# A change to a kernel

A Trainium2 kernel in Tile. Each change is traced through the code before it is run; then its result is given, and at the end why.

## The inputs

From the reference program:

~~~python
D_MODEL = 2048
BATCH = 1
SEQ = 256
DEPTH = 1
RET_HEADS = 8
RET_QK_DIM = 128
RET_V_DIM = 256
RET_CHUNK = 128
RET_ROPE_BASE = 10000.0
SWA_Q_HEADS = 32
SWA_KV_HEADS = 8
SWA_HEAD_DIM = 64
SWA_WINDOW = 128
SWA_BLOCK = 128
D_FF = 5632
NORM_EPS = 1e-6
NEG_INF = -1e30
RET_QK_W = RET_HEADS * RET_QK_DIM
RET_V_W = RET_HEADS * RET_V_DIM
SWA_Q_W = SWA_Q_HEADS * SWA_HEAD_DIM
SWA_KV_W = SWA_KV_HEADS * SWA_HEAD_DIM
IN_SIZES = [RET_QK_W, RET_QK_W, RET_V_W, RET_V_W, SWA_Q_W, SWA_KV_W, SWA_KV_W, D_MODEL, D_MODEL]
IN_WIDTH = sum(IN_SIZES)
IN_SPLITS = [int(v) for v in np.cumsum(IN_SIZES)[:-1]]
N_MOD = 9
kernel_name = 'hybrid_retention_swa_macaron_adaln'
_drawn_inputs = setup_inputs
def setup_inputs(seed: int = 0) -> dict:
    key = jax.random.key(seed)
    ks = jax.random.split(key, 18)
    f32 = jnp.float32
    D = D_MODEL
    def nrm(k, shape, scale):
        return jax.random.normal(k, shape, f32) * scale
    return {
        'x': nrm(ks[0], (BATCH, SEQ, D), 1.0),
        'c': nrm(ks[1], (BATCH, D), 1.0),
        'w_ada': nrm(ks[2], (DEPTH, D, N_MOD * D), 0.5 * D ** -0.5),
        'b_ada': nrm(ks[3], (DEPTH, N_MOD * D), 0.01),
        'norm_ffn1': 1.0 + nrm(ks[4], (DEPTH, D), 0.02),
        'w_ffn1_gu': nrm(ks[5], (DEPTH, D, 2 * D_FF), D ** -0.5),
        'w_ffn1_down': nrm(ks[6], (DEPTH, D_FF, D), D_FF ** -0.5),
        'norm_mix': 1.0 + nrm(ks[7], (DEPTH, D), 0.02),
        'w_in': nrm(ks[8], (DEPTH, D, IN_WIDTH), D ** -0.5),
        'w_ret_branch': nrm(ks[9], (DEPTH, RET_V_W, D), RET_V_W ** -0.5),
        'w_swa_branch': nrm(ks[10], (DEPTH, SWA_Q_W, D), SWA_Q_W ** -0.5),
        'w_out': nrm(ks[11], (DEPTH, D, D), D ** -0.5),
        'sinks': nrm(ks[12], (DEPTH, SWA_Q_HEADS), 1.0),
        'norm_ffn2': 1.0 + nrm(ks[13], (DEPTH, D), 0.02),
        'w_ffn2_gu': nrm(ks[14], (DEPTH, D, 2 * D_FF), D ** -0.5),
        'w_ffn2_down': nrm(ks[15], (DEPTH, D_FF, D), D_FF ** -0.5),
        'norm_final': 1.0 + nrm(ks[16], (D,), 0.02),
    }
def setup_inputs(seed=0):
    import zlib
    import numpy as np
    out = dict(_drawn_inputs(seed))
    spreads = {}
    factors = {'b_ada': 6.85,
     'norm_ffn1': 8.0,
     'norm_mix': 8.0,
     'sinks': 64.0,
     'norm_ffn2': 21.86,
     'norm_final': 8.57}
    for name, (base, spread) in spreads.items():
        noise = np.random.default_rng([zlib.crc32(name.encode()), seed]).standard_normal(out[name].shape)
        drawn = base * np.exp(spread * noise) if base else spread * noise
        out[name] = __import__('jax').numpy.asarray(drawn.astype(out[name].dtype))
    for name, factor in factors.items():
        out[name] = (out[name] * factor).astype(out[name].dtype)
    return out
~~~

## The kernel

This version passes the check below. Parts that the changes do not touch are left out, as marked.

~~~python
from contextlib import ExitStack
import numpy as np
import concourse.bass as bass
import concourse.tile as tile
from concourse import mybir
from concourse._compat import with_exitstack
F32 = mybir.dt.float32
F32R = mybir.dt.float32r
U16 = mybir.dt.uint16
AF = mybir.ActivationFunctionType
ALU = mybir.AluOpType
AX = mybir.AxisListType
PSUM = bass.MemoryType.PSUM
P = 128
S = 256
D = 2048
DFF = 5632
NT = S // P
KD = D // P
KF = DFF // P
CH = 512
KB = 4
EPS = 1e-6
RAWS = 4
EARLY = 8
RH, RDK, RDV = 8, 128, 256
QH, KVH, HD = 32, 8, 64
O_RQ, O_RK, O_RV, O_RG = 0, 1024, 2048, 4096
O_SQ, O_SK, O_SV, O_GR, O_GS = 6144, 8192, 8704, 9216, 11264
C_ID = 0
C_COS = C_ID + P
C_SIN = C_COS + NT * 64
C_MASK = C_SIN + NT * 64
C_DEC = C_MASK + 3 * P
C_END = C_DEC + RH * 2 * P
def constants():
# ... lines 37 to 44 left out
    before = np.where(i[None, :] > i[:, None], 0.0, -1e30).astype(f)
# ... lines 46 to 52 left out
    return np.ascontiguousarray(
        np.concatenate(
# ... lines 55 to 62 left out
            ],
            axis=1,
        ).astype(f)
    )
@with_exitstack
def layer_kernel(
# ... lines 69 to 73 left out
    b_ada,
    norm_ffn1,
    w_ffn1_gu,
    w_ffn1_down,
    norm_mix,
    w_in,
    w_ret_branch,
    w_swa_branch,
    w_out,
    sinks,
    norm_ffn2,
    w_ffn2_gu,
    w_ffn2_down,
    norm_final,
    consts,
    out,
):
    nc = tc.nc
    ctx.enter_context(tc.manual_schedule(engines={mybir.EngineType.SP}))
    b_ada = b_ada[0]
    one = ctx.enter_context(tc.tile_pool(name="one", bufs=1))
    raws = ctx.enter_context(tc.tile_pool(name="raws", bufs=RAWS))
    wsp = ctx.enter_context(tc.tile_pool(name="wsp", bufs=3))
    asp = ctx.enter_context(tc.tile_pool(name="asp", bufs=2))
    slots = ctx.enter_context(tc.tile_pool(name="slots", bufs=4))
    tmp = ctx.enter_context(tc.tile_pool(name="tmp", bufs=5))
    flat = ctx.enter_context(tc.tile_pool(name="flat", bufs=3))
    back = ctx.enter_context(tc.tile_pool(name="back", bufs=4))
    two = ctx.enter_context(tc.tile_pool(name="two", bufs=2))
    psa = ctx.enter_context(tc.tile_pool(name="psa", bufs=4, space=PSUM))
    psm = ctx.enter_context(tc.tile_pool(name="psm", bufs=2, space=PSUM))
    psd = ctx.enter_context(tc.tile_pool(name="psd", bufs=2, space=PSUM))
    uid = [0]
    def nm(s):
        uid[0] += 1
        return f"{s}_{uid[0]}"
    def acc_bank():
        return psa.tile([P, CH], F32, tag="acc", name=nm("pa"))
    def bank():
        return psm.tile([P, CH], F32, tag="ps", name=nm("ps"))
    def side_bank():
        return psd.tile([P, CH], F32, tag="pd", name=nm("pd"))
    def t512():
        return tmp.tile([P, CH], F32, tag="t512", name=nm("t"))
    def a512():
        return t512()
    def slot():
        return slots.tile([P, KD * S], F32, tag="slot", name=nm("slot"))
    def small(n, tag):
        return two.tile([P, n], F32, tag=tag, name=nm(tag))
    small_c = one.tile([P, C_DEC], F32, tag="small_c", name="small_c")
    ident = small_c[:, C_ID : C_ID + P]
    c_row = one.tile([P, D], F32, tag="row", name="c_row")[0:1, :]
    nc.sync.dma_start(c_row, c)
    b_rows = b_ada.rearrange("(k p) -> k p", p=P)
    rows = t512()
    def small_loads():
        nc.sync.dma_start(ident, consts[:, C_ID : C_ID + P])
        for i, src in enumerate((norm_ffn1, norm_mix, norm_ffn2)):
            nc.sync.dma_start(
                rows[i * KD : (i + 1) * KD, :P], src[0].rearrange("(k p) -> k p", p=P)
            )
        nc.sync.dma_start(rows[:, P : 2 * P], b_rows[:P])
        nc.sync.dma_start(rows[: 9 * KD - P, 2 * P : 3 * P], b_rows[P:])
    x_sb = one.tile([P, NT, D], F32, tag="x", name="x_sb")
    eps = one.tile([P, 1], F32, tag="eps", name="eps")
    nc.vector.memset(eps, EPS)
    ones = t512()[0:1, :P]
    nc.vector.memset(ones, 1.0)
    sink_b = one.tile([P, QH], F32, tag="sink", name="sink_b")
    cact = one.tile([P, D], F32, tag="cact", name="cact")
    for j in range(D // CH):
        pt = acc_bank()
        nc.tensor.matmul(pt, ones, c_row[:, j * CH : (j + 1) * CH], start=True, stop=True)
        nc.scalar.activation(cact[:, j * CH : (j + 1) * CH], pt, AF.Silu)
    gains = one.tile([P, 3, KD], F32, tag="gains", name="gains")
    bcols = one.tile([P, 9, KD], F32, tag="bcols", name="bcols")
    def columns_in():
        pt = bank()
        nc.tensor.transpose(pt[:, : 3 * KD], rows[: 3 * KD, :P], ident[: 3 * KD, : 3 * KD])
        nc.tensor.transpose(pt[:, P : 2 * P], rows[:, P : 2 * P], ident)
        nc.tensor.transpose(
            pt[:, 2 * P : P + 9 * KD],
            rows[: 9 * KD - P, 2 * P : 3 * P],
            ident[: 9 * KD - P, : 9 * KD - P],
        )
        nc.vector.tensor_copy(gains.rearrange("p g k -> p (g k)"), pt[:, : 3 * KD])
        nc.vector.tensor_copy(bcols.rearrange("p m k -> p (m k)"), pt[:, P : P + 9 * KD])
        for m in (1, 4, 7):
            nc.vector.tensor_scalar_add(bcols[:, m, :], bcols[:, m, :], 1.0)
    modc = one.tile([P, 9, KD], F32, tag="modc", name="modc")
    AQ = 4
    def ada_load(m, k, w, loads=1):
        src = w_ada[(m * KD + k) * P : (m * KD + k + 1) * P, :]
        for i in range(loads):
            at = slice(i * D // loads, (i + 1) * D // loads)
            nc.sync.dma_start(w[:, at], src[:, at])
    def ada_pass(k, w, sums, q, passes=AQ):
        at = slice(q * D // passes, (q + 1) * D // passes)
        nc.vector.tensor_tensor_reduce(
            out=w[:, at],
            in0=w[:, at],
            in1=cact[:, at],
            scale=1.0,
            scalar=0.0,
            op0=ALU.mult,
            op1=ALU.add,
            accum_out=sums[:, k, q : q + 1],
        )
    def ada_sums():
        return two.tile([P, KD, AQ], F32, tag="sums", name=nm("sums"))
    def ada_end(m, ks, sums, i=None, passes=AQ):
        dest = modc[:, m, ks]
        nc.vector.tensor_reduce(out=dest, in_=sums[:, ks, :passes], axis=AX.X, op=ALU.add)
        nc.vector.tensor_add(dest, dest, bcols[:, m, ks])
        if i is not None:
            nc.vector.tensor_mul(dest, dest, gains[:, i, ks])
    def raw_row():
        raw = raws.tile([P, KB, CH], F32, tag="raw", name=nm("raw"))
        return raw.rearrange("p k n -> p (k n)")
    def two_rows(both=None):
        both = slot() if both is None else both
        turn = [both[:, :D], both[:, D:]]
        def place():
            turn.append(turn.pop(0))
            return turn[-1]
        return place
    def conditioning(outputs, place, behind):
        tiles = [(m, k) for m, _, _ in outputs for k in range(KD)]
        held = {}
        step = 0
        for m, gain, row in outputs:
            sums = ada_sums()
            for k in range(KD):
                for q in range(AQ):
                    for i in range(step // AQ, min((step + pace["ahead"]) // AQ + 1, len(tiles))):
                        if i not in held:
                            held[i] = place()
                            ada_load(*tiles[i], held[i])
                    if behind is not None and step < 2 * AQ:
                        with tc.issue_after(behind.ins):
                            ada_pass(k, held[step // AQ], sums, q)
                    else:
                        ada_pass(k, held[step // AQ], sums, q)
                    step += 1
                    if k == KD - 1 and q == AQ - 1:
                        ada_end(m, slice(0, KD), sums, gain)
                        if row is not None:
                            gate_out(m, row)
                    yield
    def gate_out(m, row):
        ps = bank()
        nc.tensor.transpose(ps[:KD, :P], modc[:, m, :], ident)
        flat = t512()[:KD, :P]
        nc.scalar.mul(flat, ps[:KD, :P], row)
        nc.gpsimd.dma_start(gate_d[m // 3].rearrange("(k p) -> k p", p=P), flat)
    def gate_row():
        return one.tile([P, D], F32, tag="row", name=nm("row"))
    gate_d = [tc.dram_tile([D], F32, name=f"gate_d{i}") for i in range(3)]
    def gate_load(row, m):
        return nc.gpsimd.dma_start(row, gate_d[m // 3][None, :].broadcast_to([P, D]))
    pace = {"steps": iter(()), "rate": 0.0, "due": 0.0, "behind": None}
    def set_pace(outputs, halves, place, ahead):
        assert next(pace["steps"], None) is None
        pace["steps"] = conditioning(outputs, place, pace["behind"])
        pace["rate"] = len(outputs) * KD * AQ / halves
        pace["due"] = 0.0
        pace["ahead"] = ahead
    def tick():
        pace["due"] += pace["rate"]
        while pace["due"] >= 1.0:
            pace["due"] -= 1.0
            next(pace["steps"], None)
    turns = []
    def turn_step():
        for one_turn in list(turns):
            if next(one_turn, turns) is turns:
                turns.remove(one_turn)
    def soon(one_turn):
        next(one_turn)
        turns.append(one_turn)
    side = []
    def step():
        while side:
            try:
                next(side[0])
                break
            except StopIteration:
                side.pop(0)
    def load(w, kb, c0):
        raw = raws.tile([P, KB, CH], F32, tag="raw", name=nm("raw"))
        nc.sync.dma_start(raw, w[c0 // CH, :, kb * KB : (kb + 1) * KB, :])
        return raw
    def products(banks, ah, al, wh, wl, starts, ends, halves=range(NT)):
        n = ah.shape[1]
        for j in range(n):
# ... lines 270 to 281 left out
    def split(pool, tag, src, n, hi_engine="act"):
        k = src.shape[1]
        hi = pool.tile([P, 2, n], F32R, tag=tag + "h", name=nm(tag + "h"))[:, :k, :]
        lo = pool.tile([P, 2, n], F32R, tag=tag + "l", name=nm(tag + "l"))[:, :k, :]
        cast.append(nc.scalar.copy(hi, src).ins)
        del cast[:-1]
        low.append(nc.vector.tensor_sub(lo, src, hi.bitcast(F32)).ins)
        del low[:-1]
        return hi, lo
    cast, low, newest = [], [], []
    def pair_tile():
        return asp.tile([P, 2, CH], F32, tag="a", name=nm("a"))
    class Held:
        def __init__(self):
            self.hi = one.tile([P, KD, S], F32R, tag="hh", name=nm("hh"))
            self.lo = one.tile([P, KD, S], F32R, tag="hl", name=nm("hl"))
        def pair(self, k2):
            return self.hi[:, 2 * k2 : 2 * k2 + 2, :], self.lo[:, 2 * k2 : 2 * k2 + 2, :]
    class Whole:
        def __init__(self, tiles):
            self.tiles = tiles
        def pair(self, k2, home=None):
            t = self.tiles[k2 * 2 // KD]
            j = (2 * k2) % KD
            v = t.rearrange("p (k s) -> p k s", s=S)[:, j : j + 2, :]
            if home is None:
                both = pair_tile()
                home = [both[:, i].bitcast(F32R) for i in range(2)]
            hi, lo = (one_half.rearrange("p (k s) -> p k s", k=2) for one_half in home)
            nc.scalar.copy(hi, v)
            nc.vector.tensor_sub(lo, v, hi.bitcast(F32))
            return hi, lo
    def gemm_part(act, w, col0s, banks, kb, KT, ahead=None):
        pairs = [act.pair(kb * 2 + h) for h in range(2)]
        for i, c0 in enumerate(col0s):
# ... lines 317 to 327 left out
            turn_step()
    def gemm(act, w, col0s, KT=KD, ahead=None):
        banks = [[acc_bank() for _ in range(NT)] for _ in col0s]
        for kb in range(KT // KB):
            gemm_part(act, w, col0s, banks, kb, KT, None if kb else ahead)
            step()
        return banks
    def home_tile():
        return slots.tile([P, 2, KD * P], F32R, tag="slot", name=nm("home"))
    def views_of(home):
        return [home[:, i].rearrange("p (k n) -> p k n", n=CH) for i in range(2)]
    def home_views():
        return views_of(home_tile())
    def at_first_use(make):
        made = []
        def get():
            if not made:
                made.append(make())
            return made[0]
        return get
    def weight(w, kb, c0, home=None):
        raw = load(w, kb, c0)
        def part(h):
            src = raw[:, 2 * h : 2 * h + 2, :]
            if home is None:
                return split(wsp, "w", src, CH)
            hi, lo = (home[i][:, 2 * h : 2 * h + 2, :] for i in range(2))
            nc.scalar.copy(hi, src)
            nc.vector.tensor_sub(lo, src, hi.bitcast(F32))
            return hi, lo
        return part
    def weight_by_parts(w, kb, c0, home=None):
        raw = load(w, kb, c0)
        made = {}
        def high(h):
            if home is None:
                made[h] = [
                    wsp.tile([P, 2, CH], F32R, tag=tag, name=nm(tag)) for tag in ("wh", "wl")
                ]
            else:
                views = home()
                made[h] = [view[:, 2 * h : 2 * h + 2, :] for view in views]
            nc.scalar.copy(made[h][0], raw[:, 2 * h : 2 * h + 2, :])
        def low(h):
            hi, lo = made[h]
            pace["behind"] = nc.vector.tensor_sub(
                lo, raw[:, 2 * h : 2 * h + 2, :], hi.bitcast(F32)
            )
        return high, low, made
    def transpose_to(dest, src_of, n, ps=None):
        ps = ps or bank()
        for j in range(n):
            nc.tensor.transpose(ps[:, j * P : (j + 1) * P], src_of(j), ident)
        nc.any.tensor_copy(dest, ps[:, : n * P])
    def words(t):
        return t.bitcast(U16).rearrange("p (n i) -> p n i", i=2)
    def turn_by_dma(dest, src, pool=flat, tag="flat"):
        held = {}
        def apart():
            planes = pool.tile([P, CH], F32, tag=tag, name=nm("flat"))
            planes = planes.bitcast(U16).rearrange("p (i n) -> p i n", i=2)
            with tc.issue_after(cast[-1]):
                for i in range(2):
                    nc.scalar.copy(planes[:, i, :], words(src)[:, :, i])
            held["planes"] = planes
        def turn():
            turned = back.tile([P, 2, KB, P], U16, tag="back", name=nm("back"))
            nc.sync.dma_start_transpose(
                turned.rearrange("p i k n -> p (i k) n"),
                held["planes"].rearrange("p i n -> p (i n)"),
            )
            held["turned"] = turned
        into = dest.bitcast(U16).rearrange("p k (s i) -> p k s i", i=2)
        def together():
            with tc.issue_after(cast[-1]):
                for i in range(2):
                    nc.scalar.copy(into[:, :, :, i], held["turned"][:, i])
        return apart, turn, together
    def rsqrt(v, n):
        r = small(n, f"rs{n}")
        q = small(n, f"rq{n}")
        nc.scalar.activation(r, v, AF.Sqrt)
        nc.vector.reciprocal(r, r)
        nc.vector.tensor_mul(q, r, r)
        nc.vector.tensor_mul(q, q, v)
        nc.vector.tensor_scalar(
            out=q, in0=q, scalar1=-0.5, scalar2=1.5, op0=ALU.mult, op1=ALU.add
        )
        nc.vector.tensor_mul(r, r, q)
        return r
    def flat_tile():
        return flat.tile([P, CH], F32, tag="flat", name=nm("flat"))
    def square_sum(dest, src, unread=side_bank):
        nc.scalar.activation(unread(), src, AF.Square, accum_out=dest)
    def root_table():
        nc.scalar.activation(small(1, "root"), eps, AF.Abs_reciprocal_sqrt)
    def mean_of_three(ssq, t):
        b = small(1, "base")
        nc.vector.tensor_reduce(
            out=b, in_=ssq[:, t * 4 : t * 4 + 3], axis=AX.X, op=ALU.add
        )
        nc.vector.tensor_scalar(
            out=b, in0=b, scalar1=1.0 / D, scalar2=EPS, op0=ALU.mult, op1=ALU.add
        )
        return b
    HALF = -0.5
    class Root:
        def __init__(self, ssq, t):
            self.base = mean_of_three(ssq, t)
            self.last = ssq[:, t * 4 + 3 : t * 4 + 4]
            self.r, self.v, self.q = (small(1, tag) for tag in ("rs1", "var", "rq1"))
        def root(self):
            nc.scalar.activation(
                self.r, self.last, AF.Abs_reciprocal_sqrt, bias=self.base, scale=1.0 / D
            )
        def mean(self):
            nc.vector.tensor_scalar(
                out=self.v, in0=self.last, scalar1=1.0 / D, scalar2=self.base,
                op0=ALU.mult, op1=ALU.add,
            )
        def near(self):
            nc.vector.scalar_tensor_tensor(
                out=self.q, in0=self.v, scalar=self.r, in1=self.r, op0=ALU.mult, op1=ALU.mult
            )
        def nearer(self):
            nc.vector.scalar_tensor_tensor(
                out=self.r, in0=self.q, scalar=-3.0, in1=self.r, op0=ALU.add, op1=ALU.mult
            )
        def all(self):
            for piece in (self.root, self.mean, self.near, self.nearer):
                piece()
            return self.r
    def modulated(held, k, src, m_shift, act=False):
        h = t512()[:, :S]
        scale = modc[:, m_shift + 1, k : k + 1]
        shift = modc[:, m_shift, k : k + 1]
        if act:
            nc.scalar.activation(h, src, AF.Identity, bias=shift, scale=scale)
        else:
            nc.vector.tensor_scalar(
                out=h, in0=src, scalar1=scale, scalar2=shift, op0=ALU.mult, op1=ALU.add
            )
        nc.scalar.copy(held.hi[:, k, :], h)
        nc.vector.tensor_sub(held.lo[:, k, :], h, held.hi[:, k, :].bitcast(F32))
    def add_gated(bank, t, c0, gate, ssq):
        y = t512()
        xs = x_sb[:, t, c0 : c0 + CH]
        nc.vector.tensor_mul(y, bank, gate[:, c0 : c0 + CH])
        nc.vector.tensor_add(xs, xs, y)
        ci = c0 // CH
        square_sum(ssq[:, t * 4 + ci : t * 4 + ci + 1], xs)
    def later(work, then=None, quick=False):
        (a0, t0, m0), (a1, t1, m1) = work
        order = [a0, a1, None, None, None, t0, t1, None, m0]
        for f in order[:7] + order[7 + quick :]:
            yield
            if f is not None:
                f()
        m1()
        if then is not None:
            then()
    def later_by_pairs(work):
        for apart, _, _ in work:
            apart()
        for _ in range(5):
            yield
        for a in range(0, len(work), 2):
            for which in (1, 2):
                yield
                for parts in work[a : a + 2]:
                    parts[which]()
    def later_by_three(work):
        (a0, t0, m0), (a1, t1, m1), (a2, t2, m2), (a3, t3, m3) = work
        yield
        for fs in (
            (a0,), (a1,), (a2,), (), (t0, t1), (t2,), (a3,), (m0,), (m1,), (m2,), (), (t3,),
            (), (m3,),
        ):
            for f in fs:
                f()
            yield
    def later_at_once(work):
        for which, steps in enumerate((4, 1, 0)):
            for parts in work:
                parts[which]()
            for _ in range(steps):
                yield
    def swiglu_up(banks_g, banks_u, tiles, ci, parts=None, by_dma=False):
        k0 = ci * KB
        dest = tiles[k0 // KD].rearrange("p (k s) -> p k s", s=S)
        kk = k0 % KD
        work = []
        for t in range(NT):
            s = t512()
            g, u = banks_g[t], banks_u[t]
            if parts is not None:
                nc.vector.tensor_add(s, g, parts[0][t])
                nc.vector.tensor_add(parts[1][t], u, parts[1][t])
# ... lines 526 to 536 left out
        if work:
            turns.append(later(work))
    def ffn_up(held, w, tiles, first, bg=None, turned=(), ahead=None):
        for ci in range(first, DFF // CH):
            bg = bg or gemm(held, w, [ci * CH])[0]
            bu = gemm(held, w, [DFF + ci * CH], ahead=ahead)[0]
            swiglu_up(bg, bu, tiles, ci, by_dma=ci in turned)
            bg = ahead = None
    ORDERED = {mybir.EngineType.PE, mybir.EngineType.DVE, mybir.EngineType.Activation}
    def spare_of(held):
        return [
            t[:, KD // 2 :, :].rearrange("p (k a) s -> p k (a s)", a=2)
            for t in (held.hi, held.lo)
        ]
    def down_product(act, w, gate, KT, spare, before, after):
        ssq = small(NT * 4, "ssq")
        banks = gemm(act, w, [0, CH], KT=KT)
# ... lines 554 to 557 left out
        banks = [[acc_bank() for _ in range(NT)] for _ in c0s]
# ... lines 559 to 561 left out
        with tc.manual_schedule(engines=ORDERED):
# ... lines 563 to 565 left out
            def place(kb, h):
                if kb >= a:
                    halves = home[:, (kb - a) * 2 + h].rearrange("p (i n) -> p i n", i=2)
                    return [halves[:, i] for i in range(2)]
                if kb == a - 1:
                    return None
                return [back.tile([P, CH], F32R, tag="back", name=nm("back")) for _ in range(2)]
# ... lines 573 to 585 left out
            steps = [step for kb in (a - 2, a, a - 1, b) for step in late[kb]]
            def last(t, which):
                for kb, h, (wh, wl) in which:
                    products(
                        banks[1], *pairs[kb][h], wh, wl, kb + h == 0, kb == b and h == 1, [t]
                    )
# ... lines 592 to 597 left out
            def gated(t):
                y[t] = t512()
                nc.vector.tensor_mul(y[t], banks[1][t], gate[:, c0 : c0 + CH])
            def added(t):
                xs = x_sb[:, t, c0 : c0 + CH]
                nc.vector.tensor_add(xs, xs, y[t])
            def squared(t):
                square_sum(
                    ssq[:, t * 4 + 3 : t * 4 + 4], x_sb[:, t, c0 : c0 + CH], flat_tile
                )
# ... lines 608 to 612 left out
    ORDER = """
# ... lines 614 to 621 left out
    ON_ACT = (2, 3, 3, 3, 2, 3, 3, 3)
    def into_norm(m_shift, w, c0, c1):
        held = Held()
        banks = []
        ahead = {}
        parts = {}
        def before():
            wt = weight(w, 0, c0, home_views())
            for h in range(2):
                parts[0, h] = wt(h)
        def after(roots, adding, tail):
# ... lines 633 to 638 left out
            def norm(t, kb):
                xn[t, kb] = flat_tile()
                xs = x_sb[:, t, kb * CH : (kb + 1) * CH]
                nc.vector.tensor_scalar(
                    out=xn[t, kb], in0=xs, scalar1=roots[t].r, scalar2=HALF,
                    op0=ALU.mult, op1=ALU.mult,
                )
            def turn(t, kb):
                ps[t, kb] = bank(), side_bank()
                for j in range(KB):
                    js = slice(j * P, (j + 1) * P)
                    to = ps[t, kb][j >= ON_ACT[t * 4 + kb]]
                    nc.tensor.transpose(to[:, js], xn[t, kb][:, js], ident)
            def mods(t, kb, on_act):
                if (t, kb) not in hs:
                    hs[t, kb] = t512()
# ... lines 655 to 671 left out
            def of_held(t, kb):
                ks, ts = slice(kb * KB, (kb + 1) * KB), slice(t * P, (t + 1) * P)
                h4 = hs[t, kb].rearrange("p (k s) -> p k s", s=P)
                return h4, held.hi[:, ks, ts], held.lo[:, ks, ts]
            def high(t, kb):
                h4, hi, _ = of_held(t, kb)
                nc.scalar.copy(hi, h4)
            def low(t, kb):
                h4, hi, lo = of_held(t, kb)
                nc.vector.tensor_sub(lo, h4, hi.bitcast(F32))
            def head(t, kb, h):
                if not banks:
                    banks.extend(acc_bank() for _ in range(NT))
                k2 = kb * 2 + h
                products(
                    banks, *held.pair(k2), *parts[kb, h], k2 == 0, 2 * k2 + 2 == KD, [t]
                )
            whole = {"mul": gated, "add": added, "sq": squared, "tail": lambda i: tail[i]()}
            whole.update({"rs": lambda t: roots[t].root(), "v": lambda t: roots[t].mean()})
            whole.update({"q": lambda t: roots[t].near(), "r": lambda t: roots[t].nearer()})
            block = {"n": norm, "t": turn, "h": high, "l": low, "p": head}
            block["ma"] = lambda t, kb: mods(t, kb, True)
            block["md"] = lambda t, kb: mods(t, kb, False)
            for word in ORDER:
                name = word.rstrip("0123456789")
                if word[0] in "wx":
                    of, h, low_part = word[:-2], int(word[-2]), word[-1] == "d"
                    wide[of][low_part](h)
                    if low_part and of != "x":
                        parts[int(of[1]), h] = wide[of][2][h]
                elif name in whole:
                    whole[name](int(word[len(name) :]))
                else:
                    block[name](*map(int, word[len(name) :]))
            ahead.update(wide["x"][2])
        return held, banks, ahead, before, after
    gu, dn = w_ffn1_gu[0], w_ffn1_down[0]
    held = Held()
    part = [slot() for _ in range(3)]
    tiles = [slot(), part[0]]
    ring = [tiles[0][:, :D], tiles[0][:, D:]]
    beside = [pair_tile() for _ in range(2)]
    behind = [[back.tile([P, CH], F32, tag="back", name=nm("back")) for _ in range(NT)] for _ in range(2)]
    def part_of(n):
        if n < 2:
            return behind[n]
        if n >= 14:
            return [beside[n - 14][:, t, :] for t in range(NT)]
        at = ((n - 2) % 4) * NT * CH
        return [part[(n - 2) // 4][:, at + t * CH : at + (t + 1) * CH] for t in range(NT)]
    early = [ada_sums() for _ in range(2)]
    passes = 2
    rows_of = {}
    def place(m, k):
        if k < 1:
            rows_of[m, k] = raw_row()
        else:
            ring.append(ring.pop(0))
            rows_of[m, k] = ring[-1]
        ada_load(m, k, rows_of[m, k], 2 if k < 2 else 1)
    place(1, 0)
    for t in range(NT):
        nc.sync.dma_start(x_sb[:, t, :], x[0, t * P : (t + 1) * P, :])
    small_loads()
    place(0, 0)
    place(1, 1)
    place(0, 1)
    columns_in()
    def group(ks):
        for k in ks:
            for m in (1, 0):
                if (m, k) not in rows_of:
                    place(m, k)
                for q in range(passes):
                    ada_pass(k, rows_of[m, k], early[m], q, passes)
                if ks[0] == 0:
                    ada_end(m, slice(k, k + 1), early[m], 0 if m else None, passes)
                yield
        if ks[0] > 0:
            for m in (1, 0):
                ada_end(m, slice(ks[0], ks[-1] + 1), early[m], 0 if m else None, passes)
        for k in ks:
            ps = bank()
            for t in range(NT):
                xn = t512()[:, :P]
                nc.scalar.mul(xn, x_sb[:, t, k * P : (k + 1) * P], r[t])
                nc.tensor.transpose(ps[:, t * P : (t + 1) * P], xn, ident)
            modulated(held, k, ps[:, :S], 0, act=True)
    ssq = small(NT * 4, "ssq")
    for t in range(NT):
        for ci in range(4):
            square_sum(
                ssq[:, t * 4 + ci : t * 4 + ci + 1], x_sb[:, t, ci * CH : (ci + 1) * CH]
            )
    r = [Root(ssq, t).all() for t in range(NT)]
    for t in range(NT):
        nc.vector.tensor_scalar(out=r[t], in0=r[t], scalar1=HALF, scalar2=None, op0=ALU.mult)
    bounds = (0, 2, 6, 12, 16)
    groups = [range(a, b) for a, b in zip(bounds, bounds[1:])]
    banks, moved = {}, set()
    chunks = list(range(2 * EARLY))
    def load_blocks(n, ks):
        raw = raws.tile([P, KB, CH], F32, tag="raw", name=nm("raw"))
        c0 = (n % 2) * DFF + (n // 2) * CH
        nc.sync.dma_start(raw[:, : len(ks), :], gu[c0 // CH, :, ks[0] : ks[-1] + 1, :])
        return raw
    def visit(n, ks, ends, ticks=False):
        starts = n not in banks
        if starts:
            banks[n] = [acc_bank() for _ in range(NT)]
        raw_of = [(load_blocks(n, part), part) for part in (ks[:KB], ks[KB:]) if part]
        pieces = [
            (raw[:, a : a + 2, :], part[a : a + 2])
            for raw, part in raw_of
            for a in range(0, len(part), 2)
        ]
        for raw, part in pieces:
            a, b = part[0] - ks[0], part[-1] + 1 - ks[0]
            hl = slice(part[0], part[-1] + 1)
            wh, wl = split(wsp, "w", raw[:, : len(part), :], CH)
            products(
                banks[n],
                held.hi[:, hl, :],
                held.lo[:, hl, :],
                wh,
                wl,
                starts and a == 0,
                b == len(ks) and ends,
            )
            if ticks:
                tick()
    def to_parts(n):
        for p, b in zip(part_of(n), banks.pop(n)):
            if n in moved:
                nc.vector.tensor_add(p, p, b)
            else:
                nc.scalar.copy(p, b)
        moved.add(n)
    ROWS_FFN1 = [(2, None, 0.5), (4, 1, None), (3, None, None)]
    row_ring = []
    def place_row():
        return row_ring[0]() if row_ring else raw_row()
    for _ in group(groups[0]):
        pass
    for g, ks in enumerate(groups):
        final = g == len(groups) - 1
        if final:
            set_pace(ROWS_FFN1, 32 * 192 // 32, place_row, 1)
        order = chunks if (len(groups) - g) % 2 else chunks[::-1]
        coming = iter(()) if final else group(groups[g + 1])
        due = 0 if final else 2 * len(groups[g + 1])
        stay = () if final else order[-2:]
        for i, n in enumerate(order):
            visit(n, ks, n not in stay, final)
            if final:
                turn_step()
            last = len(order) - 2
            for _ in range((i + 1) * due // last - i * due // last if i < last else i == last):
                next(coming, None)
            if n in stay:
                continue
            if not final:
                to_parts(n)
            elif n % 2:
                swiglu_up(
                    banks.pop(n - 1),
                    banks.pop(n),
                    tiles,
                    n // 2,
                    (part_of(n - 1), part_of(n)),
# ... lines 842 to 847 left out
    pace["ahead"] = AQ
    ffn_up(held, gu, tiles, EARLY, turned=range(EARLY, DFF // CH))
    gate_in = gate_load(gate, 2)
    wi = w_in[0]
# ... lines 852 to 854 left out
    for t in range(NT):
        nc.gpsimd.dma_start(x_d[t], x_sb[:, t, :])
    soft = one.tile([P, NT * D], F32, tag="x", name="soft")
    planes_of = one.tile([P, D], F32, tag="row", name="planes_of")
    RATE_SOFT, RATE_AFTER = 0.25, 0.95
    row_ring.clear()
    set_pace([(7, 2, None), (6, None, None), (5, None, 1.0)], 192 / 0.95, place_row, 2)
    def rows_beside():
        for _ in range(7):
            yield
        row_ring.append(two_rows(one.tile([P, 2 * D], F32, tag="x", name="rows_x")))
        pace["ahead"] = AQ
    def in_chunk(c0):
        return gemm(held, wi, [c0])[0]
    with tc.issue_after(gate_in.ins):
        nc.gpsimd.dma_start(small_c[:, C_COS:], consts[:, C_COS:C_DEC])
        nc.gpsimd.dma_start(sink_b, sinks.broadcast_to([P, QH]))
    kvs = slot()
    skt = kvs[:, : KVH * S].rearrange("p (h s) -> p h s", h=KVH)
# ... lines 874 to 876 left out
    for t in range(NT):
        for g in range(2):
            kd = t512()
            nc.vector.tensor_copy(
                kd.rearrange("p (h a d) -> p h a d", h=4, a=2),
# ... lines 882 to 894 left out
    QUADS, HQ = QH // 4, 4
# ... lines 896 to 916 left out
        for ps, ns in ((late, slice(P, W3)), (early_q, slice(0, P))):
# ... lines 918 to 954 left out
    def quad_apart():
        with tc.issue_after(cast[-1]):
            for a in range(2):
                src = logits[:, 2 * a : 2 * a + 2, :].rearrange("p h n -> p (h n)")
                for i in range(2):
                    nc.scalar.copy(planes[:, a, i, :], words(src)[:, :, i])
    def quad_turn():
        turned = [pair_tile() for _ in range(2)]
        turned = [
            t.rearrange("p i n -> p (i n)").bitcast(U16)[:, : 4 * W3] for t in turned
        ]
        for a in range(2):
            nc.sync.dma_start_transpose(
                turned[a].rearrange("p (k n) -> p k n", n=P),
                planes[:, a].rearrange("p i n -> p (i n)"),
            )
        return turned
    def quad_together(turned):
        for a in range(2):
            into = turned_p[:, 2 * a : 2 * a + 2].rearrange("p h b q -> p (h b q)")
            with tc.issue_after(low[-1]):
                for i in range(2):
                    nc.vector.tensor_copy(
                        words(into)[:, :, i], turned[a][:, i * 2 * W3 : (i + 1) * 2 * W3]
                    )
# ... lines 980 to 994 left out
    def softmax_heads():
        turned = {}
        for at in range(4 * (QUADS + 1) + 2):
# ... lines 998 to 1006 left out
            if part == 3 and g >= 1:
                quad_together(turned.pop(g - 1))
                if g == QUADS:
                    dec.append(one.tile([P, D], F32, tag="row", name="dec"))
# ... lines 1011 to 1014 left out
    for ci in range(4):
# ... lines 1016 to 1021 left out
        def asking(ci=ci):
            asked.add(ci)
            if ci == 0:
                pace["rate"] = RATE_SOFT
                side.append(softmax_heads())
# ... lines 1027 to 1030 left out
        for ci in range(2):
# ... lines 1032 to 1061 left out
        ps = side_bank()
# ... lines 1063 to 1102 left out
    for ci in range(4):
# ... lines 1104 to 1107 left out
    def gates(p):
        sg = slot().rearrange("p (g i t n) -> p g i t n", g=2, i=2, t=NT)
        for g, off in ((0, O_GR), (1, O_GS)):
            for i in range(2):
                b = in_chunk(off + (2 * p + i) * CH)
                for t in range(NT):
                    nc.scalar.activation(sg[:, g, i, t, :], b[t], AF.Sigmoid)
        return sg
# ... lines 1116 to 1119 left out
    for ci in range(4):
# ... lines 1121 to 1154 left out
    x_sb = one.tile([P, NT, D], F32, tag="x", name="x_sb")
# ... lines 1156 to 1165 left out
    gf = one.tile([P, KD * S], F32, tag="hh", name="gf")[:, :D]
    spare = one.tile([P, 2, KD * P], F32R, tag="hl", name="spare")
    nc.gpsimd.dma_start(gf, norm_final[None, :].broadcast_to([P, D]))
    gate_load(gate, 8)
    def final(roots, adding, tail):
        for t in range(NT):
            o = [t512() for _ in range(4)]
            def scaled(ci):
                cs = slice(ci * CH, (ci + 1) * CH)
                if ci != 1:
                    nc.vector.tensor_mul(o[ci], x_sb[:, t, cs], gf[:, cs])
                else:
                    nc.vector.scalar_tensor_tensor(
                        out=o[ci], in0=x_sb[:, t, cs], scalar=HALF, in1=gf[:, cs],
                        op0=ALU.mult, op1=ALU.mult,
                    )
# ... lines 1182 to 1203 left out
_INS = [
# ... lines 1205 to 1222 left out
_BY_CHUNK = [
# ... lines 1224 to 1232 left out
_OUTS = [((1, S, D), "float32")]
def kernel(**inputs):
# ... lines 1235 to 1249 left out
    for name, v in given.items():
        a = _np.ascontiguousarray(v)
        arrays[f"in_{name}_dram"] = a
        args.append(
            nc.dram_tensor(
# ... lines 1255 to 1257 left out
    for i, (shape, dtype) in enumerate(_OUTS):
        dt = _mybir.dt.from_np(_np.dtype(dtype))
        args.append(nc.dram_tensor(f"out_{i}_dram", shape, dt, kind="ExternalOutput").ap())
# ... lines 1261 to 1266 left out
~~~

## The check

Each version is built for the chip and then run in the instruction-level simulator with its race detector on. The run must end, and the outputs must be finite and agree with the reference within bounds. A version can fail by a data race, a semaphore race, a deadlock, NaN or inf, wrong values, a read of memory that it has not written, or a refusal by the build. The simulator fills memory that was never written with NaN and refuses most reads of bytes that still belong to an earlier tile. Tile gives a tile its slot at its first write; tiles of one tag take their slots in the order in which the code first writes them, while other ready work may be reordered; a deadlock over slots is found when the kernel is built. The race detector takes semaphore waits and drains, with what follows from them, as order. Queue order serves between TensorE's matmuls and transposes, except in the row-tile case below; on another engine it does not order a compute instruction's write after an earlier compute instruction's read, whatever the distance. It also counts as data races, when nothing orders them, two engines on one PSUM bank and 32-partition quadrant, reads included; two matmuls from different row tiles of one tiling mode into one bank and quadrant; and two Pool instructions in which different Q7 cores both read or both write the same 16 partitions, the cores being counted from each operand's start partition. A wait on an engine's compute instruction covers its earlier compute instructions. Most reads of SBUF or PSUM bytes last written under another tensor's name are refused, padding included.

## Change 1, to the kernel above

~~~diff
--- before.py
+++ after.py
@@ -103,6 +103,7 @@
     psa = ctx.enter_context(tc.tile_pool(name="psa", bufs=4, space=PSUM))
     psm = ctx.enter_context(tc.tile_pool(name="psm", bufs=2, space=PSUM))
     psd = ctx.enter_context(tc.tile_pool(name="psd", bufs=2, space=PSUM))
+    HALF = -0.5
     uid = [0]
     def nm(s):
         uid[0] += 1
@@ -128,13 +129,14 @@
     b_rows = b_ada.rearrange("(k p) -> k p", p=P)
     rows = t512()
     def small_loads():
-        nc.sync.dma_start(ident, consts[:, C_ID : C_ID + P])
-        for i, src in enumerate((norm_ffn1, norm_mix, norm_ffn2)):
-            nc.sync.dma_start(
-                rows[i * KD : (i + 1) * KD, :P], src[0].rearrange("(k p) -> k p", p=P)
-            )
-        nc.sync.dma_start(rows[:, P : 2 * P], b_rows[:P])
-        nc.sync.dma_start(rows[: 9 * KD - P, 2 * P : 3 * P], b_rows[P:])
+        nc.scalar.dma_start(ident, consts[:, C_ID : C_ID + P])
+        nc.scalar.dma_start(rows[:, P : 2 * P], b_rows[:P])
+        nc.scalar.dma_start(rows[:KD, :P], norm_ffn1[0].rearrange("(k p) -> k p", p=P))
+        for i, src in enumerate((norm_mix, norm_ffn2)):
+            nc.gpsimd.dma_start(
+                rows[i * KD : (i + 1) * KD, 3 * P :], src[0].rearrange("(k p) -> k p", p=P)
+            )
+        nc.gpsimd.dma_start(rows[: 9 * KD - P, 2 * P : 3 * P], b_rows[P:])
     x_sb = one.tile([P, NT, D], F32, tag="x", name="x_sb")
     eps = one.tile([P, 1], F32, tag="eps", name="eps")
     nc.vector.memset(eps, EPS)
@@ -142,24 +144,27 @@
     nc.vector.memset(ones, 1.0)
     sink_b = one.tile([P, QH], F32, tag="sink", name="sink_b")
     cact = one.tile([P, D], F32, tag="cact", name="cact")
-    for j in range(D // CH):
+    def spread(j):
         pt = acc_bank()
         nc.tensor.matmul(pt, ones, c_row[:, j * CH : (j + 1) * CH], start=True, stop=True)
         nc.scalar.activation(cact[:, j * CH : (j + 1) * CH], pt, AF.Silu)
     gains = one.tile([P, 3, KD], F32, tag="gains", name="gains")
     bcols = one.tile([P, 9, KD], F32, tag="bcols", name="bcols")
-    def columns_in():
+    all_b = bcols.rearrange("p m k -> p (m k)")
+    def columns_first():
         pt = bank()
-        nc.tensor.transpose(pt[:, : 3 * KD], rows[: 3 * KD, :P], ident[: 3 * KD, : 3 * KD])
+        nc.tensor.transpose(pt[:, :KD], rows[:KD, :P], ident[:KD, :KD])
         nc.tensor.transpose(pt[:, P : 2 * P], rows[:, P : 2 * P], ident)
-        nc.tensor.transpose(
-            pt[:, 2 * P : P + 9 * KD],
-            rows[: 9 * KD - P, 2 * P : 3 * P],
-            ident[: 9 * KD - P, : 9 * KD - P],
-        )
-        nc.vector.tensor_copy(gains.rearrange("p g k -> p (g k)"), pt[:, : 3 * KD])
-        nc.vector.tensor_copy(bcols.rearrange("p m k -> p (m k)"), pt[:, P : P + 9 * KD])
-        for m in (1, 4, 7):
+        nc.scalar.mul(gains[:, 0, :], pt[:, :KD], HALF)
+        nc.scalar.copy(all_b[:, :P], pt[:, P : 2 * P])
+    def columns_rest():
+        pt = bank()
+        n, at = 2 * KD, 9 * KD - P
+        nc.tensor.transpose(pt[:, :n], rows[:n, 3 * P :], ident[:n, :n])
+        nc.tensor.transpose(pt[:, P : P + at], rows[:at, 2 * P : 3 * P], ident[:at, :at])
+        nc.vector.tensor_copy(gains[:, 1:, :].rearrange("p g k -> p (g k)"), pt[:, :n])
+        nc.vector.tensor_copy(all_b[:, P:], pt[:, P : P + at])
+        for m in (4, 7):
             nc.vector.tensor_scalar_add(bcols[:, m, :], bcols[:, m, :], 1.0)
     modc = one.tile([P, 9, KD], F32, tag="modc", name="modc")
     AQ = 4
@@ -184,8 +189,13 @@
         return two.tile([P, KD, AQ], F32, tag="sums", name=nm("sums"))
     def ada_end(m, ks, sums, i=None, passes=AQ):
         dest = modc[:, m, ks]
-        nc.vector.tensor_reduce(out=dest, in_=sums[:, ks, :passes], axis=AX.X, op=ALU.add)
-        nc.vector.tensor_add(dest, dest, bcols[:, m, ks])
+        if passes > 1:
+            nc.vector.tensor_reduce(
+                out=dest, in_=sums[:, ks, :passes], axis=AX.X, op=ALU.add
+            )
+            nc.vector.tensor_add(dest, dest, bcols[:, m, ks])
+        else:
+            nc.vector.tensor_add(dest, sums[:, ks, 0], bcols[:, m, ks])
         if i is not None:
             nc.vector.tensor_mul(dest, dest, gains[:, i, ks])
     def raw_row():
@@ -430,7 +440,6 @@
             out=b, in0=b, scalar1=1.0 / D, scalar2=EPS, op0=ALU.mult, op1=ALU.add
         )
         return b
-    HALF = -0.5
     class Root:
         def __init__(self, ssq, t):
             self.base = mean_of_three(ssq, t)
@@ -457,18 +466,15 @@
             for piece in (self.root, self.mean, self.near, self.nearer):
                 piece()
             return self.r
-    def modulated(held, k, src, m_shift, act=False):
-        h = t512()[:, :S]
-        scale = modc[:, m_shift + 1, k : k + 1]
-        shift = modc[:, m_shift, k : k + 1]
-        if act:
-            nc.scalar.activation(h, src, AF.Identity, bias=shift, scale=scale)
-        else:
-            nc.vector.tensor_scalar(
-                out=h, in0=src, scalar1=scale, scalar2=shift, op0=ALU.mult, op1=ALU.add
-            )
-        nc.scalar.copy(held.hi[:, k, :], h)
-        nc.vector.tensor_sub(held.lo[:, k, :], h, held.hi[:, k, :].bitcast(F32))
+    def modulated(h, k, src, m_shift):
+        nc.scalar.activation(
+            h, src, AF.Identity,
+            bias=modc[:, m_shift, k : k + 1], scale=modc[:, m_shift + 1, k : k + 1],
+        )
+    def parts_of_h(held, k, h):
+        h = h.rearrange("p (k s) -> p k s", s=S)
+        nc.scalar.copy(held.hi[:, k : k + 2, :], h)
+        nc.vector.tensor_sub(held.lo[:, k : k + 2, :], h, held.hi[:, k : k + 2, :].bitcast(F32))
     def add_gated(bank, t, c0, gate, ssq):
         y = t512()
         xs = x_sb[:, t, c0 : c0 + CH]
@@ -720,7 +726,6 @@
         at = ((n - 2) % 4) * NT * CH
         return [part[(n - 2) // 4][:, at + t * CH : at + (t + 1) * CH] for t in range(NT)]
     early = [ada_sums() for _ in range(2)]
-    passes = 2
     rows_of = {}
     def place(m, k):
         if k < 1:
@@ -729,46 +734,126 @@
             ring.append(ring.pop(0))
             rows_of[m, k] = ring[-1]
         ada_load(m, k, rows_of[m, k], 2 if k < 2 else 1)
-    place(1, 0)
+    firsts = (2 * EARLY - 1, 2 * EARLY - 2)
+    def first_tile(i, k):
+        n = firsts[i]
+        c0 = (n % 2) * DFF + (n // 2) * CH
+        at = 2 * i + k
+        nc.sync.dma_start(first_raw[:, at, :], gu[c0 // CH, :, k, :])
     for t in range(NT):
         nc.sync.dma_start(x_sb[:, t, :], x[0, t * P : (t + 1) * P, :])
     small_loads()
+    place(1, 0)
     place(0, 0)
+    first_raw = raws.tile([P, KB, CH], F32, tag="raw", name=nm("raw"))
+    for n in range(2):
+        first_tile(n, 0)
     place(1, 1)
     place(0, 1)
-    columns_in()
-    def group(ks):
-        for k in ks:
+    for n in range(2):
+        first_tile(n, 1)
+    ssq = small(NT * 4, "ssq")
+    r = small(NT, "rs2")
+    def square(t, ci, on_act):
+        dest = ssq[:, t * 4 + ci : t * 4 + ci + 1]
+        xs = x_sb[:, t, ci * CH : (ci + 1) * CH]
+        if on_act:
+            square_sum(dest, xs)
+            return
+        nc.vector.tensor_tensor_reduce(
+            out=flat_tile(), in0=xs, in1=xs, scale=1.0, scalar=0.0,
+            op0=ALU.mult, op1=ALU.add, accum_out=dest,
+        )
+    def turned_x(k0):
+        xn = [t512()[:, : 2 * P] for _ in range(NT)]
+        for t in range(NT):
+            nc.scalar.mul(xn[t], x_sb[:, t, k0 * P : (k0 + 2) * P], r[:, t : t + 1])
+        turned = [bank()[:, :S] for _ in range(2)]
+        for i in range(2):
+            for t in range(NT):
+                nc.tensor.transpose(
+                    turned[i][:, t * P : (t + 1) * P], xn[t][:, i * P : (i + 1) * P], ident
+                )
+        return turned
+    def group(ks, passes=2):
+        for k0 in ks[::2]:
+            for k in (k0, k0 + 1):
+                for m in (1, 0):
+                    if (m, k) not in rows_of:
+                        place(m, k)
+                    for q in range(passes):
+                        ada_pass(k, rows_of[m, k], early[m], q, passes)
+                    yield
             for m in (1, 0):
-                if (m, k) not in rows_of:
-                    place(m, k)
-                for q in range(passes):
-                    ada_pass(k, rows_of[m, k], early[m], q, passes)
-                if ks[0] == 0:
-                    ada_end(m, slice(k, k + 1), early[m], 0 if m else None, passes)
-                yield
-        if ks[0] > 0:
-            for m in (1, 0):
-                ada_end(m, slice(ks[0], ks[-1] + 1), early[m], 0 if m else None, passes)
-        for k in ks:
-            ps = bank()
+                ada_end(m, slice(k0, k0 + 2), early[m], 0 if m else None, passes)
+            h = t512()
+            for i, src in enumerate(turned_x(k0)):
+                modulated(h[:, i * S : (i + 1) * S], k0 + i, src, 0)
+            parts_of_h(held, k0, h)
+    banks, moved = {n: [acc_bank() for _ in range(NT)] for n in firsts}, set()
+    def end_of(m, k):
+        dest = modc[:, m, k : k + 1]
+        nc.vector.scalar_tensor_tensor(
+            out=dest, in0=early[m][:, k, 0:1], scalar=early[m][:, k, 1:2],
+            in1=bcols[:, m, k : k + 1], op0=ALU.add, op1=ALU.add,
+        )
+        if m:
+            nc.vector.tensor_mul(dest, dest, gains[:, 0, k : k + 1])
+    def whole_products(k, h):
+        for i, n in enumerate(firsts):
             for t in range(NT):
-                xn = t512()[:, :P]
-                nc.scalar.mul(xn, x_sb[:, t, k * P : (k + 1) * P], r[t])
-                nc.tensor.transpose(ps[:, t * P : (t + 1) * P], xn, ident)
-            modulated(held, k, ps[:, :S], 0, act=True)
-    ssq = small(NT * 4, "ssq")
-    for t in range(NT):
-        for ci in range(4):
-            square_sum(
-                ssq[:, t * 4 + ci : t * 4 + ci + 1], x_sb[:, t, ci * CH : (ci + 1) * CH]
-            )
-    r = [Root(ssq, t).all() for t in range(NT)]
-    for t in range(NT):
-        nc.vector.tensor_scalar(out=r[t], in0=r[t], scalar1=HALF, scalar2=None, op0=ALU.mult)
+                nc.tensor.matmul(
+                    banks[n][t], h[:, k * S + t * P : k * S + (t + 1) * P],
+                    first_raw[:, 2 * i + k, :], start=k == 0, stop=k == 1,
+                )
+    with tc.manual_schedule(engines=ORDERED):
+        spread(0)
+        spread(1)
+        square(0, 0, True)
+        spread(2)
+        for ci in (1, 2, 3):
+            square(0, ci, False)
+        square(1, 0, True)
+        spread(3)
+        square(1, 1, True)
+        columns_first()
+        for ci in (2, 3):
+            square(1, ci, False)
+        root_table()
+        ada_pass(0, rows_of[1, 0], early[1], 0, 2)
+        v, q = small(NT, "rvar"), small(NT, "rq2")
+        nc.vector.tensor_reduce(
+            out=v, in_=ssq.rearrange("p (t c) -> p t c", t=NT), axis=AX.X, op=ALU.add
+        )
+        nc.vector.tensor_scalar(
+            out=v, in0=v, scalar1=1.0 / D, scalar2=EPS, op0=ALU.mult, op1=ALU.add
+        )
+        nc.scalar.activation(r, v, AF.Abs_reciprocal_sqrt)
+        ada_pass(0, rows_of[1, 0], early[1], 1, 2)
+        nc.vector.tensor_mul(q, r, r)
+        nc.vector.tensor_mul(q, q, v)
+        nc.vector.scalar_tensor_tensor(
+            out=r, in0=q, scalar=-3.0, in1=r, op0=ALU.add, op1=ALU.mult
+        )
+        nc.vector.tensor_scalar_add(bcols[:, 1, :], bcols[:, 1, :], 1.0)
+        first_x = turned_x(0)
+        ada_pass(0, rows_of[0, 0], early[0], 0, 2)
+        end_of(1, 0)
+        ada_pass(0, rows_of[0, 0], early[0], 1, 2)
+        end_of(0, 0)
+        h = t512()
+        modulated(h[:, :S], 0, first_x[0], 0)
+        whole_products(0, h)
+        for m in (1, 0):
+            for i in range(2):
+                ada_pass(1, rows_of[m, 1], early[m], i, 2)
+            end_of(m, 1)
+        modulated(h[:, S:], 1, first_x[1], 0)
+        parts_of_h(held, 0, h)
+        whole_products(1, h)
+    columns_rest()
     bounds = (0, 2, 6, 12, 16)
     groups = [range(a, b) for a, b in zip(bounds, bounds[1:])]
-    banks, moved = {}, set()
     chunks = list(range(2 * EARLY))
     def load_blocks(n, ks):
         raw = raws.tile([P, KB, CH], F32, tag="raw", name=nm("raw"))
@@ -811,22 +896,28 @@
     row_ring = []
     def place_row():
         return row_ring[0]() if row_ring else raw_row()
-    for _ in group(groups[0]):
-        pass
     for g, ks in enumerate(groups):
         final = g == len(groups) - 1
         if final:
             set_pace(ROWS_FFN1, 32 * 192 // 32, place_row, 1)
         order = chunks if (len(groups) - g) % 2 else chunks[::-1]
-        coming = iter(()) if final else group(groups[g + 1])
+        coming = iter(()) if final else group(groups[g + 1], 1 if g == 0 else 2)
         due = 0 if final else 2 * len(groups[g + 1])
         stay = () if final else order[-2:]
         for i, n in enumerate(order):
+            if g == 0 and n in firsts:
+                to_parts(n)
+                continue
             visit(n, ks, n not in stay, final)
             if final:
                 turn_step()
             last = len(order) - 2
-            for _ in range((i + 1) * due // last - i * due // last if i < last else i == last):
+            if g == 0:
+                by = [min(due, -(-(j - 1) * due // 12)) for j in (i, i + 1)]
+                by = by[1] - by[0]
+            else:
+                by = (i + 1) * due // last - i * due // last if i < last else i == last
+            for _ in range(by + (g == 0 and i == last)):
                 next(coming, None)
             if n in stay:
                 continue
~~~

### Trace

1. The diff, hunk by hunk.
 - `HALF` moves to the top of the function.
 - `small_loads` moves from SP to the ACT and Pool queues. `norm_mix` and `norm_ffn2` go to `rows[0:32, 384:512]`, and `norm_ffn1` stays at `rows[:16, :128]`.
 - `spread(j)` wraps the silu loop. `columns_in` splits into `columns_first` (psm bank, ACT copies) and `columns_rest` (psm bank, DVE copies).
 - `ada_end` gains a one-pass branch. `modulated` takes `h`, and `parts_of_h` splits two k blocks into `held`.
 - `first_raw` (tag "raw") holds four blocks for n=15 and n=14. `r` (tag "rs2"), `square`, `turned_x` and a pairwise `group` are new.
 - A manual section on PE, DVE and ACT computes k=0,1 and puts the products of chunks 15 and 14 into four psa banks.
 - The group loop drops the run of `group(groups[0])`, skips `firsts` at g=0 with `continue`, and counts the steps of `coming` by a new formula at g=0.

2. Are all of `rows`' bytes written before they are transposed? `columns_first` reads `rows[:16, :128]` (norm_ffn1) and `rows[:, 128:256]`. `columns_rest` reads `rows[:32, 384:512]`, filled by i=0 at rows 0–15 and i=1 at rows 16–31, and `rows[:16, 256:384]`, since 9*16-128=16. Each has its DMA in `small_loads`. All operands start at partition 0, so they share the first row tile. No gap here.

3. Does the constant -0.5 survive? `r` ends as `(q - 3) * r`, about -2 times the root. `nc.scalar.mul(gains[:, 0, :], pt[:, :KD], HALF)` puts -0.5 into the ffn1 gain, and the product of scale and normalised x is right again. The shift is not multiplied by the gain. `all_b[:, :P]` covers m=0..7 and `columns_rest` fills m=8. The +1 for m=1 is in the manual section before `end_of(1, 0)`, and `columns_rest` does m=4 and 7. The values agree.

4. Are `ssq`'s eight columns all written? Row tile t=0: ci 0 on ACT, ci 1,2,3 on DVE. t=1: ci 0,1 on ACT, ci 2,3 on DVE. That is eight, and the reduce through `"p (t c) -> p t c"` has c=4. Tile generates the waits between ACT and DVE.

5. Do the psa slots suffice? The four spreads write first, then `banks[15]` and `banks[14]` take four banks at their first write in `whole_products`. Each spread's bank is released after its Silu read, which precedes in the manual ACT order. At g=0 the order is `chunks[::-1]` because (4-0)%2=0, so n=15 and n=14 come first and `to_parts` empties all four banks before `visit(13)` needs two. No cycle appears.

6. psm and tmp in the manual section: `columns_first` takes one psm bank, `turned_x(0)` two. The third bank needs the ACT copies of `columns_first`, which stand earlier. t512 holds `rows`, `ones`, two `xn` and `h`, which is five of five. These fit.

7. `first_raw`: index `2 * i + k`, four values 0..3, loaded by `first_tile(0,0)`, `(1,0)`, `(0,1)`, `(1,1)`. For n=15, c0 = 5632+3584 = 9216, block 18, the same expression as `load_blocks`. raws holds `place(1,0)`, `place(0,0)` and `first_raw`, three of four. fp32 `h` and `first_raw` are both SBUF operands of one matmul, 128 by 512 into one bank, with `start` at k=0 and `stop` at k=1. The Trainium skill's PSUM page requires the first matmul of a group to carry the clearing flag and allows 512 fp32 per bank; both hold.

8. Who writes `held` for k=0,1? `parts_of_h(held, 0, h)` after both `modulated` calls, covering blocks 0 and 1. `visit` for n=13..0 at g=0 reads `held.hi[:, 0:2, :]`. Written.

9. Who writes `held` for k=2..5, read at g=1? The generator `group(range(2, 6), 1)`. Its steps, counted: k0=2 yields after (2,m=1), (2,m=0), (3,1), (3,0), so yields 1–4. The fifth `next` runs `ada_end`, `turned_x(2)`, `parts_of_h(held, 2, h)` and goes on to (4,1), yield 5. Yields 6, 7, 8 follow for (4,0), (5,1), (5,0). Only a ninth `next` runs `ada_end` for 4..5, `turned_x(4)` and `parts_of_h(held, 4, h)`. So nine steps are needed.

10. How many steps does g=0 give? due = 8, last = 14, and f(j) = `min(due, -(-(j - 1) * due // 12))`, which is ceil((j-1)*8/12) capped at 8. Values: f(1)=0, f(2)=1, f(3)=2, f(4)=2, f(5)=3, f(13)=8, f(14)=8, f(15)=8, f(16)=8. The step at i is f(i+1)-f(i).
 - i=0: n=15, `to_parts`, `continue`; its share f(1)-f(0)=0 is not run.
 - i=1: n=14, `continue` too; its share f(2)-f(1)=1 is skipped.
 - i=2: f(3)-f(2)=1. i=3: 0. i=4: 1. Through i=13 the sum telescopes to f(14)-f(2)=8-1=7.
 - i=14: f(15)-f(14)=0, plus `(g == 0 and i == last)` = 1.
 - i=15: 0, and `i == last` is false.
 The total is 8, against the nine of step 9.

11. Does the precedence of the unary minus change that? `-(j - 1) * due // 12` is (-(1)*8)//12 = -8//12 = -1 at j=2, and the outer minus gives 1. So f(2)=1 stands. The replaced formula for the same group gives 14*8//14 = 8 over i=0..13 plus 1 at i=14, which is nine, since no trip was skipped. The new count is one short.

12. Could another line finish the generator? `coming` is rebound at g=1 to `group(groups[2], 2)`, range(6, 12), whose `parts_of_h` calls go to 6, 8 and 10. The manual section writes only 0 and 1. No printed line writes `held.hi[:, 4:6, :]` or `held.lo[:, 4:6, :]` of this `Held` tile.

13. Who reads them? At g=1 order is `chunks`, and `visit(0, range(2, 6), ...)` has pieces part 2..3 and part 4..5. The second has `hl = slice(4, 6)`, and `products` receives `held.hi[:, 4:6, :]` and `held.lo[:, 4:6, :]` as the activation operand (its body is left out, but it is the multiply). This `Held` is the first "hh"/"hl" tile, so those bytes were never written by anything.

14. The g≥1 counts, for completeness: due=12 gives 12 plus 1, and due=8 gives 8 plus 1, each one more than the yields. Those generators finish. `sums[:, ks, 0]` in the one-pass branch is [P, 2], matching `dest`.

15. Forecast: the fault met first is certain on every schedule, because it is a Python count at build time. Blocks 4 and 5 of the first `held` are never produced, and the first visit of group 1 reads them. That is a read of unwritten SBUF, ahead of any NaN reaching an output. No other place traced gave a fault.

Verdict before the run: it reads memory that it has not written, or goes out of bounds (chance of passing: 3 in 100).

### Result

The version read memory that it had not written, or went out of bounds.

~~~text
RuntimeError: Attempt to read data for sbuf tensor hh_3_112 (id: 17) accessed memory that's uninitialized
~~~

## Trying a fix

Steps 9 to 13 found it: `hh_3` is `held.hi` of the first `Held`, third name after `rows` and `ones`; the message gives no byte range. A repair must supply the ninth `next`; starting the count at j=2, after both skipped trips, retains the formula's even spreading.

~~~diff
--- before.py
+++ after.py
@@ -914,5 +914,5 @@
             last = len(order) - 2
             if g == 0:
-                by = [min(due, -(-(j - 1) * due // 12)) for j in (i, i + 1)]
+                by = [min(due, -(-(j - 2) * due // 12)) for j in (i, i + 1)]
                 by = by[1] - by[0]
             else:
~~~

Now f(2)=0 and f(14)=8, so trips 2 to 13 give eight steps and trip 14 gives the ninth, which runs `parts_of_h(held, 4, h)` before group 1 reads blocks 4 and 5. Slots and tile sizes stay as they were; only some steps come a trip later. The risk is a race or wrong value in the new manual section that the early stop hid, which the trace did not find. Chance of passing: 88 in 100.

The patched version passed the check.

The run confirms the count for the check; the patched version was not run on a chip. The patch cures the fault: the ninth `next` writes the missing blocks, and nothing of the change is given up. The forecast's "only some steps come a trip later" is false: the second, fourth and sixth calls come one trip earlier (i=3, 6 and 9) and the eighth two earlier (i=12).

## Why change 1 failed

The deciding rule, that never-written memory may as a rule not be read, comes from the check and the message; the count comes from the code. Before the change no trip of g=0 left the loop ahead of the count, so eight steps and the one at `i == last` always ran the generator to its tail. The fault would reach a chip too (not run): the code lets it multiply whatever SBUF holds there.

The trace in hindsight. The forecast of the trace was right. Steps 9 and 10 decided it and hold: nine `next` calls needed, eight given. Step 11 rightly checked the unary minus, and steps 12 and 13 found no other writer and the first reader. Step 13 leans on `products`, whose body is left out, though its arguments are printed. The result confirms an uninitialised read of an `hh` tile, not which blocks; the pass of the patched version, which alters only the count, bears the blocks out. It also shows that the check finds no further fault in the change.

To carry over. When a loop that drives a generator gains a `continue` or a new count of its steps, recount the `next` calls that really run against the yields plus the one that runs the tail, and see who writes the tail's tiles.
